# A change to a kernel

A Trainium2 kernel in raw Bass. Each change is traced through the code before it is run; then its result is given, and at the end why.

## The inputs

From the reference program:

~~~python
D_MODEL = 1024
BATCH = 1
SEQ = 128
DEPTH = 1
DEC_BATCH = 1
DEC_SEQ = 512
PAST_LEN = 256
GRID_W = 64
NA_HEADS = 8
HEAD_DIM = 64
NA_WIDTH = NA_HEADS * HEAD_DIM
WIN_ROWS = 8
WIN_COLS = 16
POOL_WINDOWS = (2, 4, 8, 16)
N_POOL_GROUPS = 4
POOL_GROUP_DIM = 128
POOL_WIDTH = N_POOL_GROUPS * POOL_GROUP_DIM
POOL_OUT_DIM = D_MODEL // N_POOL_GROUPS
N_EXPERTS = 16
CAPACITY_FACTOR = 2
D_EXPERT = 2752
N_MOD = 6
Q_BLOCK = 128
IN_WIDTH = 3 * NA_WIDTH + POOL_WIDTH + 2 * D_MODEL
EPS = 1e-6
NEG_INF = -1e30
kernel_name = "hybrid_na_pool_ecmoe_diffusion_step"
_drawn_inputs = setup_inputs
def setup_inputs(seed: int = 0) -> dict:
    key = jax.random.key(seed)
    ks = jax.random.split(key, 24)
    def nrm(k, shape, s):
        return jax.random.normal(k, shape, jnp.float32) * s
    return {
        'x_prompt': nrm(ks[0], (BATCH, SEQ, D_MODEL), 1.0),
        'x_sample': nrm(ks[1], (DEC_BATCH, DEC_SEQ, D_MODEL), 1.0),
        'cache_k': nrm(ks[2], (DEC_BATCH, DEPTH, PAST_LEN, NA_HEADS, HEAD_DIM), 1.0),
        'cache_v': nrm(ks[3], (DEC_BATCH, DEPTH, PAST_LEN, NA_HEADS, HEAD_DIM), 1.0),
        'c': nrm(ks[4], (DEC_BATCH, D_MODEL), 1.0),
        'c_ctx': nrm(ks[5], (D_MODEL,), 1.0),
        'norm1_g': 1.0 + nrm(ks[6], (DEPTH, D_MODEL), 0.02),
        'norm2_g': 1.0 + nrm(ks[7], (DEPTH, D_MODEL), 0.02),
        'w_ada': nrm(ks[8], (DEPTH, D_MODEL, N_MOD * D_MODEL), 0.5 * D_MODEL ** -0.5),
        'b_ada': nrm(ks[9], (DEPTH, N_MOD * D_MODEL), 0.02),
        'w_in': nrm(ks[10], (DEPTH, D_MODEL, IN_WIDTH), D_MODEL ** -0.5),
        'q_norm_g': 1.0 + nrm(ks[11], (DEPTH, HEAD_DIM), 0.02),
        'k_norm_g': 1.0 + nrm(ks[12], (DEPTH, HEAD_DIM), 0.02),
        'rpb': nrm(ks[13], (DEPTH, NA_HEADS, 2 * WIN_ROWS - 1, 2 * WIN_COLS - 1), 0.1),
        'w_att_proj': nrm(ks[14], (DEPTH, NA_WIDTH, D_MODEL), NA_WIDTH ** -0.5),
        'w_pool': nrm(ks[15], (DEPTH, N_POOL_GROUPS, POOL_GROUP_DIM, POOL_OUT_DIM), POOL_GROUP_DIM ** -0.5),
        'pool_scale': 1.0 + nrm(ks[16], (DEPTH, D_MODEL), 0.02),
        'w_out': nrm(ks[17], (DEPTH, D_MODEL, D_MODEL), D_MODEL ** -0.5),
        'w_router': nrm(ks[18], (DEPTH, D_MODEL, N_EXPERTS), D_MODEL ** -0.5),
        'w_gate_e': nrm(ks[19], (DEPTH, N_EXPERTS, D_MODEL, D_EXPERT), D_MODEL ** -0.5),
        'w_up_e': nrm(ks[20], (DEPTH, N_EXPERTS, D_MODEL, D_EXPERT), D_MODEL ** -0.5),
        'w_down_e': nrm(ks[21], (DEPTH, N_EXPERTS, D_EXPERT, D_MODEL), D_EXPERT ** -0.5),
    }
def setup_inputs(seed=0):
    import zlib
    import numpy as np
    out = dict(_drawn_inputs(seed))
    spreads = {}
    factors = {'cache_k': 5.817,
     'cache_v': 4.794,
     'norm1_g': 2.865,
     'norm2_g': 8.0,
     'q_norm_g': 8.0,
     'k_norm_g': 3.116,
     'rpb': 200.0,
     'pool_scale': 8.0}
    for name, (base, spread) in spreads.items():
        noise = np.random.default_rng([zlib.crc32(name.encode()), seed]).standard_normal(out[name].shape)
        drawn = base * np.exp(spread * noise) if base else spread * noise
        out[name] = __import__('jax').numpy.asarray(drawn.astype(out[name].dtype))
    for name, factor in factors.items():
        out[name] = (out[name] * factor).astype(out[name].dtype)
    return out
~~~

## The kernel

This version passes the check below. Parts that the changes do not touch are left out, as marked.

~~~python
from contextlib import ExitStack
import numpy as np
import concourse.bass as bass
from concourse import mybir
D = 1024
KD = D // 128
LAT, CTX = 512, 128
TOK = LAT + CTX
NT = TOK // 128
GRID_W, GRID_R = 64, 8
H, DH = 8, 64
PAST = 256
NE = 16
F = 2752
CAP_L, CAP_C = 2 * LAT // NE, 2 * CTX // NE
SLOTS = CAP_L + CAP_C
FC = 512
NCH = -(-F // FC)
NFB = -(-F // 128)
RING = 6
SLOT = KD * 512
PIECE = SLOT // 2
WBUF = 3
STREAM = 3
EPS = 1e-6
UNITS = 4 * H
WINDOW_BASE = (0, 8, 24, 32)
BIAS_VARIANT = (0, 1, 1, 2)
POOL_HALO = 8
ADA1 = [("ada", n) for n in range(4)]
QKV = [("in", 1), ("in", 0), ("in", 2)]
GATES = [("in", n) for n in range(3, 8)]
ADA2 = [("ada", n) for n in range(4, 12)]
TAIL = [("att", 0), ("out", 0), ("out", 1)]
CHUNKS = ADA1 + QKV + GATES + ADA2 + TAIL
C_QKV, C_GATES, C_ADA2, C_TAIL = 4, 7, 12, 20
USES = [len([i for i in range(len(CHUNKS)) if i % STREAM == s]) if s < STREAM else 0 for s in range(RING)]
def start(c):
    return 0 if c == 0 else F - (NCH - c) * FC
def width(c):
    return start(c + 1) - start(c) if c + 1 < NCH else FC
def fblocks(c):
    w = width(c)
    n = 128 if w % 128 == 0 else w // 2
    return [(f, n) for f in range(0, w, n)]
ORDER = [("gate", 0), ("up", 0)]
for _c in range(1, NCH):
    ORDER += [("gate", _c), ("up", _c), ("down", _c - 1)]
ORDER += [("down", NCH - 1)]
PIECES = []
for _j, (_kind, _c) in enumerate(ORDER):
    if _kind == "down":
        _n = len(fblocks(_c))
        PIECES += [(_j, _kind, _c, b, 2) for b in range(0, _n, 2)]
# ... lines 55 to 58 left out
NP = len(PIECES)
assert NP % WBUF == 0 and len(ORDER) % RING == 0
FIRST = {p[1:3]: min(i for i, q in enumerate(PIECES) if q[1:3] == p[1:3]) for p in PIECES}
LAST = {p[1:3]: max(i for i, q in enumerate(PIECES) if q[1:3] == p[1:3]) for p in PIECES}
SCALE_AT = 1
SCATTER_AT = 4
def step_kernel(nc, a, out):
    f32, f32r, u32 = mybir.dt.float32, mybir.dt.float32r, mybir.dt.uint32
    ALU = mybir.AluOpType
    ACT = mybir.ActivationFunctionType
    AX = mybir.AxisListType.X
# ... lines 70 to 80 left out
    NR = H * 15 * 31
    with ExitStack() as ctx:
        top = [-(-nc.sbuf_base // 64) * 64]
        def place(name, offset, shape, dt=f32):
            return nc.alloc_sbuf_tensor_at(name, shape, dt, offset=offset)
        def sb(name, shape, dt=f32):
            n = 4 * int(np.prod(shape[1:]))
            top[0] += -(-n // 32) * 32
            return place(name, top[0] - -(-n // 32) * 32, shape, dt)
        def sem(name):
            return ctx.enter_context(nc.semaphore(name))
        rpb_pad = nc.dram_tensor("rpb_pad", [1, NR + 32], f32, kind="Internal").ap()
        xn_rows = nc.dram_tensor("xn_rows", [TOK, D], f32, kind="Internal").ap()
# ... lines 94 to 115 left out
        x_rows = sb("x_rows", [SLOTS, D])
        xe_hi = sb("xe_hi", [128, KD, SLOTS], f32r)
        xe_lo = sb("xe_lo", [128, KD, SLOTS], f32r)
        hid = sb("hid", [SLOTS, 2, FC])
        hT_hi = sb("hT_hi", [128, 2, 4, SLOTS], f32r)
        hT_lo = sb("hT_lo", [128, 2, 4, SLOTS], f32r)
        y_f = sb("y_f", [128, D])
        y_hi = sb("y_hi", [SLOTS, D], f32r)
        y_lo = sb("y_lo", [SLOTS, D], f32r)
        back = sb("back", [SLOTS, TOK], f32r)
        iota = sb("iota", [SLOTS, TOK])
# ... lines 127 to 129 left out
        stream = [mixer[:, s * SLOT:(s + 1) * SLOT] for s in range(STREAM)]
        xe_f = y_f[:, 0:KD * SLOTS].rearrange("p (k s) -> p k s", s=SLOTS)
        def at(buf, start, *shape):
            n = 1
            for s in shape:
                n *= s
            v = buf[:, start:start + n]
            if len(shape) == 2:
                return v.rearrange("p (a b) -> p a b", b=shape[1])
            if len(shape) == 3:
                return v.rearrange("p (a b c) -> p a b c", b=shape[1], c=shape[2])
            return v
# ... lines 142 to 198 left out
        ps = ctx.enter_context(nc.psum_tensor("ps", [128, 8, 512], f32))
# ... lines 200 to 229 left out
        rows_saved = [sem("rows_saved0"), sem("rows_saved1")]
        gate2_ready, iota_loaded = sem("gate2_ready"), sem("iota_loaded")
        dve_step = sem("dve_step")
        hi_ready, lo_ready, pieces_used = sem("hi_ready"), sem("lo_ready"), sem("pieces_used")
        slots_refilled, gathers_begun = sem("slots_refilled"), sem("gathers_begun")
        place_ready, gathered, xe_turned = sem("place_ready"), sem("gathered"), sem("xe_turned")
        xe_scaled, xe_mod, xe_high, xe_ready = sem("xe_scaled"), sem("xe_mod"), sem("xe_high"), sem("xe_ready")
        silu_ready, h_done, h_turned = sem("silu_ready"), sem("h_done"), sem("h_turned")
        h_high, hT_ready = sem("h_high"), sem("hT_ready")
        y_scaled, y_high, y_ready = sem("y_scaled"), sem("y_high"), sem("y_ready")
        back_ready, scattered, added = sem("back_ready"), sem("scattered"), sem("added")
        block = ctx.enter_context(nc.Block())
        def chunk_read(i):
            if i < C_QKV:
                return mod_done, i + 1
            if i < C_GATES:
                return proj_done, NT * (i - C_QKV + 1)
            if i < C_ADA2:
                return gate_done, 4 * (i - C_GATES + 1)
            if i < C_TAIL:
                return mod_done, C_QKV + i - C_ADA2 + 1
            return (branches_done, KD) if i == C_TAIL else (out_done, NT)
        def chunk_slot(i):
            return stream[i % STREAM].rearrange("p (k n) -> p k n", n=512)
        def expert_dst(j):
            kind, c = ORDER[j]
            n = D if kind == "down" else width(c)
            blocks = len(fblocks(c)) if kind == "down" else KD
            return slots[j % RING][:, 0:blocks * n].rearrange("p (b n) -> p b n", n=n)
        def load_expert(eng, e, j, free_at=None):
            kind, c = ORDER[j]
            dst = expert_dst(j)
            if free_at is not None:
                eng.wait_ge(lo_ready, free_at)
                eng.sem_inc(slots_refilled, 1)
            if kind == "down":
                n = fblocks(c)[0][1]
                dst = dst[0:n]
                src = w_down[ds(e, 1), start(c):start(c) + width(c), :].rearrange("e (b p) n -> (e p) b n", p=n)
            else:
                w = w_gate if kind == "gate" else w_up
                src = w[ds(e, 1), :, :, start(c):start(c) + width(c)].rearrange("e p k f -> (e p) k f")
            eng.dma_start(dst, src).then_inc(slot_loaded[j % RING], 16)
        def arrived(e, j):
            return e * (16 * (len(ORDER) // RING)) + 16 * (USES[j % RING] + j // RING + 1)
        def piece_shape(p):
            j, kind, c, b0, nb = PIECES[p]
            return (fblocks(c)[0][1], nb * D) if kind == "down" else (128, nb * width(c))
        def piece(p):
            j, kind, c, b0, nb = PIECES[p]
            return expert_dst(j)[0:piece_shape(p)[0], b0:b0 + nb, :].rearrange("p b n -> p (b n)")
        def pieces_before(j):
            return len([p for p in PIECES if p[0] < j])
        @block.sync
        def _(sp):
            for r in range(GRID_R):
                sp.dma_start(x[r:128:GRID_R, 0:4, :], xs[r]).then_inc(x_loaded, 16)
            sp.dma_start(x[:, 4, :], a["x_prompt"][0]).then_inc(x_loaded, 16)
            for i, (kind, n) in enumerate(CHUNKS):
                if i >= STREAM:
                    sp.wait_ge(*chunk_read(i - STREAM))
                s = i % STREAM
                if kind == "att":
                    sp.dma_start(stream[s].rearrange("p (k n) -> p k n", n=D), w_att).then_inc(slot_loaded[s], 16)
                else:
                    w = {"ada": w_ada, "in": w_in, "out": w_out}[kind]
                    sp.dma_start(chunk_slot(i), w[:, :, n * 512:(n + 1) * 512]).then_inc(slot_loaded[s], 16)
                if i == 2:
                    sp.dma_start(k_past, a["cache_k"][0, 0].rearrange("(t p) h d -> p t (h d)", p=128)
                                 ).then_inc(past_loaded, 16)
                    sp.dma_start(v_past, a["cache_v"][0, 0].rearrange("(t p) h d -> p t (h d)", p=128)
                                 ).then_inc(past_loaded, 16)
                if i == C_QKV + 1:
                    sp.wait_ge(pad_written, 48)
                    for r in range(GRID_R):
                        for h in range(H):
                            src = bass.AP(rpb_pad.tensor, (h * 15 + 7 - r) * 31, [[1, 16], [31, GRID_R], [1, 48]])
                            sp.dma_start(rpb_wide[r:128:GRID_R, h], src).then_inc(wide_loaded, 16)
                if i == C_GATES + 1:
                    sp.wait_ge(bias_ready, 3)
                    sp.dma_start(w_pool, a["w_pool"][0].rearrange("g p n -> p g n")).then_inc(pool_loaded, 16)
            sp.wait_ge(gate_done, 20)
            sp.dma_start(w_router, a["w_router"][0].rearrange("(k p) n -> p k n", p=128)).then_inc(router_loaded, 16)
            sp.wait_ge(merged, KD)
            for j in (2, 3, 4, 5):
                load_expert(sp, 0, j)
            sp.wait_ge(out_done, NT)
            for j in (0, 1):
                load_expert(sp, 0, j)
            sp.wait_ge(best_ready, 1)
            sp.wait_ge(rows_saved[0], 16 * 3)
            sp.wait_ge(rows_saved[1], 16 * 2)
            sp.dma_start(iota[:, :], a["const_iota"]).then_inc(iota_loaded, 16)
            J = len(ORDER)
            with sp.Fori(0, NE - 1) as e:
                for j in range(RING, J + RING):
                    free_at = e * NP + pieces_before(j - RING + 1)
                    load_expert(sp, e + j // J, j % J, free_at)
            for j in range(RING, J):
                load_expert(sp, NE - 1, j, (NE - 1) * NP + pieces_before(j - RING + 1))
            sp.wait_ge(added, 1 + (NE + 1) * 2 * NT)
            for r in range(GRID_R):
                sp.dma_start(ys[r], x[r:128:GRID_R, 0:4, :]).then_inc(stored, 16)
            sp.dma_start(out["y_prompt"][0], x[:, 4, :]).then_inc(stored, 16)
            sp.wait_ge(stored, 16 * (GRID_R + 1 + 1))
            sp.wait_ge(kstate_stored, 16)
        @block.tensor
        def _(pe):
            mm, tr = nc.tensor.matmul, nc.tensor.transpose
            def chunk_arrived(i):
                pe.wait_ge(slot_loaded[i % STREAM], 16 * (i // STREAM + 1))
# ... lines 341 to 351 left out
            def modulation(i0, i1):
                for i in range(i0, i1):
                    chunk_arrived(i)
                    w = chunk_slot(i)
                    for b in range(4):
                        n = CHUNKS[i][1] * 4 + b
                        for k in range(KD):
                            last = mm(ps[:, 6, 2 * n:2 * n + 2], w[:, k, b * 128:(b + 1) * 128], condT[:, :, k],
                                      start=(k == 0), stop=(k == KD - 1))
                    last.then_inc(mod_done, 1)
# ... lines 362 to 400 left out
            NU = UNITS + 2
            for u in range(NU + 3):
# ... lines 403 to 427 left out
                if 2 <= u <= NU + 1:
                    m = u - 2
                    pe.wait_ge(probsT_ready, m + 1)
                    j = m // H
                    if m % H == 0 and j >= 2:
                        pe.wait_ge(att_scaled, j - 1)
                    if m < UNITS:
# ... lines 435 to 445 left out
                    last.then_inc(pv_done, 1)
                if u >= 3 and (u - 3) % H == H - 1 or u == NU + 2:
                    j = min((u - 3) // H, 4)
                    pe.wait_ge(att_scaled, j + 1)
# ... lines 450 to 535 left out
            def turn_gathered(e):
                pe.wait_ge(gathered, 16 * (e + 1))
                for d in range(KD):
                    last = tr(ps[:, d // 4 * 2, d % 4 * SLOTS:(d % 4 + 1) * SLOTS], x_rows[:, d * 128:(d + 1) * 128],
                              ident[0:SLOTS, 0:SLOTS])
                last.then_inc(xe_turned, 1)
            def turn_hidden(e, c):
                pe.wait_ge(h_done, e * NCH + c + 1)
                for b, (f, n) in enumerate(fblocks(c)):
                    last = tr(ps[0:n, 6, b * SLOTS:(b + 1) * SLOTS], hid[:, c % 2, f:f + n], ident[0:SLOTS, 0:SLOTS])
                last.then_inc(h_turned, 1)
            def scatter(e, i):
                pe.wait_ge(added, e * 2 * NT + i + 1)
                t, half = divmod(i, 2)
                for n, y in enumerate((y_hi, y_lo)):
                    last = mm(ps[:, 7, :], back[:, t * 128:(t + 1) * 128], y[:, half * 512:(half + 1) * 512],
                              start=(n == 0), stop=(n == 1))
                last.then_inc(scattered, 1)
            pe.wait_ge(gate2_ready, 1)
            turn_gathered(0)
            with pe.Fori(0, NE) as e:
                for p, (j, kind, c, b0, nb) in enumerate(PIECES):
                    hi, lo = w_hi[:, p % WBUF, :], w_lo[:, p % WBUF, :]
                    last_piece = p == LAST[kind, c]
                    if kind == "down":
                        if p == FIRST[kind, c]:
                            pe.wait_ge(hT_ready, e * NCH + c + 1)
                            if c == 0:
                                pe.wait_ge(y_scaled, e + 1)
                        kb = fblocks(c)[0][1]
                        first_of_all, last_of_all = c == 0 and b0 == 0, c == NCH - 1 and last_piece
                        pairs = [(hT_hi, hi), (hT_lo, hi)], [(hT_hi, lo)]
                        for part in range(2):
                            pe.wait_ge((hi_ready, lo_ready)[part], e * NP + p + 1)
                            for b in range(nb):
                                for half in range(2):
                                    for n, (h, w) in enumerate(pairs[part]):
                                        last = mm(ps[0:SLOTS, 4 + half, :], h[0:kb, c % 2, b0 + b, :],
                                                  w[0:kb, b * D + half * 512:b * D + (half + 1) * 512],
                                                  start=(first_of_all and part == 0 and b == 0 and n == 0),
                                                  stop=(last_of_all and part == 1 and b == nb - 1))
                    else:
                        bank, w0 = c % 2 + (2 if kind == "up" else 0), width(c)
                        if p == FIRST[kind, c]:
                            if c < 2:
                                pe.wait_ge(xe_ready, e + 1)
                            else:
                                pe.wait_ge(h_done, e * NCH + c - 1)
                        pairs = [(xe_hi, hi), (xe_lo, hi)], [(xe_hi, lo)]
                        for part in range(2):
                            pe.wait_ge((hi_ready, lo_ready)[part], e * NP + p + 1)
                            for b in range(nb):
                                for n, (h, w) in enumerate(pairs[part]):
                                    last = mm(ps[0:SLOTS, bank, 0:w0], h[:, b0 + b, :], w[:, b * w0:(b + 1) * w0],
                                              start=(b0 + b == 0 and part == 0 and n == 0),
                                              stop=(last_piece and part == 1 and b == nb - 1))
                    last.then_inc(pieces_used, 1)
                    if 0 <= p - SCATTER_AT < 2 * NT:
                        if p == SCATTER_AT:
                            pe.wait_ge(y_ready, e + 1)
                            pe.wait_ge(back_ready, e + 1)
                        scatter(e, p - SCATTER_AT)
                    if kind == "gate" and c >= 1 and last_piece:
                        turn_hidden(e, c - 1)
                    if (kind, c) == ("up", NCH - 1) and last_piece:
                        turn_gathered(e + 1)
                    if (kind, c) == ("down", NCH - 2) and last_piece:
                        turn_hidden(e, NCH - 1)
            pe.wait_ge(y_ready, NE + 1)
            pe.wait_ge(back_ready, NE + 1)
            for i in range(2 * NT):
                scatter(NE, i)
        @block.scalar
        def _(act):
            A = nc.scalar.activation
            pieces = [("c", 0), ("c_ctx", 8), ("norm1_g", 16), ("norm2_g", 24), ("pool_scale", 32), ("b_ada", 40)]
            for name, r in pieces:
                src = a[name] if name == "c_ctx" else a[name][0]
                act.dma_start(rows[r:r + src.shape[0] // 128, :], src.rearrange("(k p) -> k p", p=128)
                              ).then_inc(rows_loaded, 16)
            for i, name in enumerate(("q_norm_g", "k_norm_g")):
                for half in range(2):
                    act.dma_start(rows[88 + i:89 + i, half * DH:(half + 1) * DH], a[name]).then_inc(rows_loaded, 16)
            act.dma_start(keep[:, :], a["const_keep"]).then_inc(consts_loaded, 16)
            act.dma_start(misc[:, 4096:4544], a["const_mixer"]).then_inc(consts_loaded, 16)
            act.dma_start(kg_row, a["k_norm_g"].broadcast_to([128, DH])).then_inc(consts_loaded, 16)
            act.dma_start(rpb_pad[:, 16:16 + NR], rpb_flat).then_inc(pad_written, 16)
            act.dma_start(rpb_pad[:, 0:16], rpb_flat[:, 0:16]).then_inc(pad_written, 16)
            act.dma_start(rpb_pad[:, 16 + NR:32 + NR], rpb_flat[:, NR - 16:NR]).then_inc(pad_written, 16)
            act.wait_ge(x_loaded, 16 * (GRID_R + 1))
            for t in range(NT):
                A(xn[t % 2], x[:, t, :], ACT.Square, accum_out=ss1[:, t:t + 1]).then_inc(squared1, 1)
                act.wait_ge(squared1, t + 1)
            act.wait_ge(ms1_ready, 1)
            A(rs1, ss1, ACT.Sqrt).then_inc(root1, 1)
            act.wait_ge(vec_ready, 1)
            A(sigT, vecT[:, 0:2 * KD], ACT.Sigmoid).then_inc(cond_sig, 1)
            for t in range(NT):
                act.wait_ge(x_turned, t + 1)
                b = 2 * (t % 3)
                A(hT[:, :, t * 128:(t + 1) * 128].rearrange("p (a k) n -> p a k n", a=2),
                  ps[:, b:b + 2, :].rearrange("p a (k n) -> p a k n", n=128), ACT.Copy).then_inc(h_copied, 1)
            for t in range(2):
                act.wait_ge(past_turned, t + 1)
                A(kT[:, :, TOK + t * 128:TOK + (t + 1) * 128],
                  ps[:, 7 * t, :].rearrange("p (k n) -> p k n", n=128), ACT.Copy).then_inc(past_ready, 1)
            def turned_out(m):
                act.wait_ge(qk_turned, m + 1)
                dst = (kT, qT)[m // NT][:, :, m % NT * 128:(m % NT + 1) * 128]
                A(dst, ps[:, 4 + m % 2, :].rearrange("p (k n) -> p k n", n=128), ACT.Copy,
                  scale=gT[:, 0, 1 - m // NT:2 - m // NT]).then_inc(qkT_ready, 1)
            for i in range(3 * NT):
                act.wait_ge(proj_done, i + 1)
                if i < 2 * NT:
                    if i >= 2:
                        act.wait_ge(qk_ms, i - 1)
                    A(squares[i % 2], ps[:, i % 4, :], ACT.Square).then_inc(qk_squared, 1)
                    act.wait_ge(qk_ms, i + 1)
                    A(rs_qk[i % 2], ss_qk[i % 2], ACT.Sqrt).then_inc(qk_root, 1)
                else:
                    A(v_tok[:, i - 2 * NT, :], ps[:, i % 4, :], ACT.Copy).then_inc(v_copied, 1)
                if 1 <= i <= 2 * NT:
# ... lines 658 to 664 left out
            NU = UNITS + 2
# ... lines 666 to 692 left out
                      lat.rearrange("p (c r) -> p r c", r=GRID_R), ACT.Copy).then_inc(gate_copied, 1)
                    A(u_ctx[:, i, POOL_HALO:POOL_HALO + CTX], con, ACT.Copy).then_inc(gate_copied, 1)
                else:
                    g = (gaT if i < 12 else gbT)[:, (i - 4) % KD, :]
                    A(g[:, 0:LAT], lat, ACT.Sigmoid).then_inc(gate_copied, 1)
                    A(g[:, LAT:TOK], con, ACT.Sigmoid).then_inc(gate_copied, 1)
            for i in range(4):
                act.wait_ge(row_done, i + 1)
                A(gate1_row[:, i // 2, i % 2 * 512:(i % 2 + 1) * 512], ps[:, 7, :], ACT.Copy).then_inc(row_copied, 1)
            for t in range(NT):
                act.wait_ge(x2_ready, t + 1)
                A(square_junk, x[:, t, :], ACT.Square, accum_out=ss2[:, t:t + 1]).then_inc(squared2, 1)
                act.wait_ge(ms2_ready, t + 1)
                A(rs2[:, t:t + 1], ss2[:, t:t + 1], ACT.Sqrt).then_inc(root2, 1)
                act.wait_ge(xn2_ready, t + 1)
                act.dma_start(xn_rows[t * 128:(t + 1) * 128, :], xn2[t % 2]
                              ).then_inc(rows_saved[t % 2], 16)
            act.wait_ge(max2_ready, 1)
            A(aff, aff, ACT.Exp).then_inc(exp2_ready, 1)
            def high_columns(e):
                act.wait_ge(xe_mod, e + 1)
                A(xe_hi[:, :, :], xe_f, ACT.Copy).then_inc(xe_high, 1)
            def silu(e, c):
                act.wait_ge(pieces_used, WBUF + e * NP + LAST["gate", c] + 1)
                if c < 2:
                    act.wait_ge(h_turned, e * NCH + NCH)
                else:
                    act.wait_ge(h_turned, e * NCH + NCH + c - 1)
                A(hid[:, c % 2, 0:width(c)], ps[0:SLOTS, c % 2, 0:width(c)], ACT.Silu).then_inc(silu_ready, 1)
            def high_hidden(e, c):
                act.wait_ge(h_turned, e * NCH + NCH + c + 1)
                kb, nb = fblocks(c)[0][1], len(fblocks(c))
                A(hT_hi[0:kb, c % 2, 0:nb, :], ps[0:kb, 6, 0:nb * SLOTS].rearrange("p (b s) -> p b s", s=SLOTS),
                  ACT.Copy).then_inc(h_high, 1)
            def high_rows(e):
                act.wait_ge(y_scaled, e + 1)
                act.wait_ge(scattered, 2 * NT * (e + 1))
                A(y_hi[:, :], y_f[0:SLOTS, :], ACT.Copy).then_inc(y_high, 1)
            high_columns(0)
            with act.Fori(0, NE) as e:
                for p, (j, kind, c, b0, nb) in enumerate(PIECES):
                    if p == FIRST[kind, c]:
                        act.wait_ge(slot_loaded[j % RING], arrived(e, j))
                    act.wait_ge(pieces_used, e * NP + p + 1)
                    rows_, n = piece_shape(p)
                    A(w_hi[0:rows_, p % WBUF, 0:n], piece(p), ACT.Copy).then_inc(hi_ready, 1)
                    for cc in range(NCH):
                        if p == min(LAST["gate", cc] + 1, NP - 1):
                            silu(e, cc)
                        if cc < NCH - 1 and p == LAST["up", cc + 1]:
                            high_hidden(e, cc)
                    if p == SCALE_AT + 1:
                        high_rows(e)
                    if p == FIRST["down", NCH - 2] + 1:
                        high_columns(e + 1)
                high_hidden(e, NCH - 1)
            high_rows(NE)
        @block.vector
        def _(dve):
            V = nc.vector
            steps = [0]
            def then(ins):
                steps[0] += 1
                ins.then_inc(dve_step, 1)
                dve.wait_ge(dve_step, steps[0])
            dve.wait_ge(squared1, NT)
            V.tensor_scalar(ss1, ss1, 1.0 / D, EPS, ALU.mult, ALU.add).then_inc(ms1_ready, 1)
            dve.wait_ge(root1, 1)
            then(V.reciprocal(rs1, rs1))
            for t in range(NT):
                if t >= 2:
                    dve.wait_ge(x_turned, t - 1)
                V.tensor_scalar(xn[t % 2], x[:, t, :], rs1[:, t:t + 1], None, ALU.mult).then_inc(x_normed, 1)
                if t == 0:
                    dve.wait_ge(vec_done, 1)
                    V.tensor_copy(vecT[:, :], ps[:, 7, 0:90]).then_inc(vec_ready, 1)
                    dve.wait_ge(vec_ready, 1)
                    V.tensor_scalar(gT[:, 0, 0:1], vecT[:, 88:89], DH ** -0.5, None, ALU.mult)
                    V.tensor_copy(gT[:, 0, 1:2], vecT[:, 89:90])
                if t == 1:
                    dve.wait_ge(cond_sig, 1)
                    V.tensor_tensor(condT.rearrange("p a k -> p (a k)"), sigT, vecT[:, 0:2 * KD], ALU.mult
                                    ).then_inc(cond_ready, 1)
            b_ada = vecT[:, 40:88]
            dve.wait_ge(mod_done, C_QKV)
            then(V.tensor_tensor(modT[:, 0:16, :], ps[:, 6, 0:32].rearrange("p (n c) -> p n c", c=2),
                                 b_ada[:, 0:16].unsqueeze(2).broadcast_to([128, 16, 2]), ALU.add))
            then(V.scalar_tensor_tensor(scale1[:, :, :], modT[:, 8:16, :], 1.0,
                                        vecT[:, 16:24].unsqueeze(2).broadcast_to([128, 8, 2]), ALU.add, ALU.mult))
            dve.wait_ge(h_copied, NT)
            for k in range(KD):
                V.tensor_scalar(hT[:, k, 0:LAT], hT[:, k, 0:LAT], scale1[:, k, 0:1], modT[:, k, 0:1], ALU.mult, ALU.add)
                V.tensor_scalar(hT[:, k, LAT:TOK], hT[:, k, LAT:TOK], scale1[:, k, 1:2], modT[:, k, 1:2],
                                ALU.mult, ALU.add).then_inc(h_ready, 1)
            for i in range(2 * NT):
                dve.wait_ge(qk_squared, i + 1)
                then(V.tensor_reduce(ss_qk[i % 2], squares[i % 2].rearrange("p (h d) -> p h d", d=DH), AX, ALU.add))
                V.tensor_scalar(ss_qk[i % 2], ss_qk[i % 2], 1.0 / DH, EPS, ALU.mult, ALU.add).then_inc(qk_ms, 1)
                dve.wait_ge(qk_root, i + 1)
                then(V.reciprocal(rs_qk[i % 2], rs_qk[i % 2]))
                if i >= 2:
                    dve.wait_ge(qk_turned, i - 1)
                V.tensor_tensor(normed[i % 2].rearrange("p (h d) -> p h d", d=DH),
                                ps[:, i % 4, :].rearrange("p (h d) -> p h d", d=DH),
                                rs_qk[i % 2].unsqueeze(2).broadcast_to([128, H, DH]), ALU.mult).then_inc(qk_normed, 1)
                if i == NT - 1:
                    dve.wait_ge(qk_normed, NT)
                    V.tensor_tensor(k_state, normed[i % 2].rearrange("p (h d) -> p h d", d=DH),
                                    kg_row.unsqueeze(1).broadcast_to([128, H, DH]), ALU.mult).then_inc(kstate_ready, 1)
            NU = UNITS + 2
            dve.wait_ge(bias_ready, 3)
            def finish_tile(j):
                dve.wait_ge(pv_done, min(H * (j + 1), NU))
                sums = expsum[:, j * H:(j + 1) * H]
                then(V.reciprocal(inv_sum, sums))
                if j == 0:
                    dve.wait_ge(kstate_stored, 16)
                if j >= 2:
                    dve.wait_ge(att_turned, j - 1)
                V.tensor_tensor(att[j % 2].rearrange("p (h d) -> p h d", d=DH),
                                ps[:, 5 + j % 2, :].rearrange("p (h d) -> p h d", d=DH),
                                inv_sum.unsqueeze(2).broadcast_to([128, H, DH]), ALU.mult).then_inc(att_scaled, 1)
            def copy_turned(j):
                dve.wait_ge(att_turned, j + 1)
                V.tensor_copy(attT[:, :, j * 128:(j + 1) * 128],
                              ps[:, 7, :].rearrange("p (k n) -> p k n", n=128)).then_inc(attT_ready, 1)
            for u in range(NU):
# ... lines 820 to 826 left out
                else:
                    V.tensor_reduce(negmax_c[:, u - UNITS:H:2], s.rearrange("p (h n) -> p h n", n=128), AX, ALU.max,
                                    negate=True).then_inc(max_ready, 1)
                if u >= 10 and u % H == 2 and u < NU - 1:
                    finish_tile(u // H - 1)
                if u >= 12 and u % H == 5:
                    copy_turned(u // H - 1)
            finish_tile(3)
# ... lines 835 to 839 left out
            for g in range(4):
                dve.wait_ge(gate_copied, 2 * (g + 1))
                for u_set, L, order in ((u_lat, LAT, True), (u_ctx, CTX, False)):
# ... lines 843 to 858 left out
                    else:
                        dst, fi, ui = pooledT[:, g, LAT:TOK], f[:, c:c + L], u[:, c:c + L]
                    V.scalar_tensor_tensor(dst, fi, 1.0 / (2 << g), ui, ALU.mult, ALU.subtract).then_inc(pooled_ready, 1)
                    dve.wait_ge(pooled_ready, 2 * g + (1 if order else 2))
            dve.wait_ge(mod_done, C_QKV + len(ADA2))
# ... lines 864 to 908 left out
            then(V.tensor_reduce(rmax, logits, AX, ALU.max))
            V.tensor_tensor(aff, logits, rmax.unsqueeze(2).broadcast_to([128, NT, NE]), ALU.subtract
                            ).then_inc(max2_ready, 1)
            dve.wait_ge(exp2_ready, 1)
# ... lines 913 to 917 left out
            V.tensor_copy(affN[:, 0:LAT].rearrange("p (r c) -> p r c", c=GRID_W),
                          ps[0:NE, 7, :].rearrange("p (c r) -> p r c", r=GRID_R))
            then(V.tensor_copy(affN[:, LAT:TOK], ps[0:NE, 4, 0:CTX]))
            for o, m, s0, cap in ((0, LAT, 0, CAP_L), (LAT, CTX, CAP_L, CAP_C)):
                src, dst = affN[:, o:o + m], left[:, o:o + m]
                for n in range(s0, s0 + cap, 8):
                    then(V.max(best[:, n:n + 8], src))
                    V.max_index(found[:, n:n + 8], best[:, n:n + 8], src)
                    then(V.match_replace(dst, best[:, n:n + 8], src, -1.0))
                    src = dst
            lat = found[:, 0:CAP_L]
            then(V.tensor_scalar(found_col[:, 0:CAP_L], lat, GRID_W - 1, 3, ALU.bitwise_and, ALU.logical_shift_left))
            then(V.tensor_scalar(lat, lat, 6, None, ALU.logical_shift_right))
            then(V.tensor_tensor(lat, lat, found_col[:, 0:CAP_L], ALU.bitwise_or))
            then(V.tensor_copy(best_place, found))
            V.tensor_scalar(best_place[:, CAP_L:SLOTS], best_place[:, CAP_L:SLOTS], float(LAT), None, ALU.add
                            ).then_inc(best_ready, 1)
            for i in range(4):
                if i:
                    dve.wait_ge(row_done, 4 + i)
                cols = modT[:, 40 + i // 2 * 4:44 + i // 2 * 4, i % 2:i % 2 + 1]
                V.tensor_tensor(diag, ident.unsqueeze(1).broadcast_to([128, 4, 128]),
                                cols.broadcast_to([128, 4, 128]), ALU.mult).then_inc(diag_ready, 1)
                if i == 0:
                    dve.wait_ge(best_turned, 1)
                    V.memset(gates[:, 0:1], 0.0)
                    V.memset(places[:, NE:NE + 2], 0.0)
                    V.tensor_copy(gates[:, 1:NE + 1], ps[0:SLOTS, 5, 0:NE])
                    then(V.tensor_copy(places[:, 0:NE], ps[0:SLOTS, 5, NE:2 * NE]))
                    then(V.tensor_copy(places_int[:, :], places[:, :]))
                    V.tensor_copy(place_now[:, :], places_int[:, 0:1]).then_inc(place_ready, 1)
            dve.wait_ge(row_done, 8)
            dve.wait_ge(rows_saved[0], 16 * 3)
            dve.wait_ge(rows_saved[1], 16 * 2)
            V.tensor_copy(gate2_row[:, :].rearrange("p (a n) -> p a n", a=2), ps[0:SLOTS, 0:2, :]
                          ).then_inc(gate2_ready, 1)
            V.memset(ps[0:SLOTS, 4:6, :], 0.0).then_inc(pieces_used, WBUF)
            V.memset(back[:, :].bitcast(f32), 0.0).then_inc(back_ready, 1)
            dve.sem_inc(scattered, 2 * NT)
            dve.sem_inc(added, 1)
            dve.sem_inc(h_turned, NCH)
            def fit_columns(e):
                dve.wait_ge(xe_turned, e + 1)
                X = ps[:, 0:3:2, 0:4 * SLOTS].rearrange("p a (k s) -> p a k s", s=SLOTS)
                xe4 = xe_f.rearrange("p (a k) s -> p a k s", a=2)
                for s, (o, m) in enumerate(((0, CAP_L), (CAP_L, CAP_C))):
                    last = V.tensor_tensor(xe4[:, :, :, o:o + m], X[:, :, :, o:o + m],
                                           scale2[:, :, s:s + 1].rearrange("p (a k) o -> p a k o", a=2)
                                           .broadcast_to([128, 2, 4, m]), ALU.mult)
                last.then_inc(xe_scaled, 1)
                dve.wait_ge(xe_scaled, e + 1)
                for s, (o, m) in enumerate(((0, CAP_L), (CAP_L, CAP_C))):
                    last = V.tensor_tensor(xe_f[:, :, o:o + m], xe_f[:, :, o:o + m],
                                           modT[:, 24:32, s:s + 1].broadcast_to([128, 8, m]), ALU.add)
                last.then_inc(xe_mod, 1)
            def low_columns(e):
                dve.wait_ge(xe_high, e + 1)
                V.tensor_tensor(xe_lo[:, :, :], xe_f, xe_hi[:, :, :].bitcast(f32), ALU.subtract).then_inc(xe_ready, 1)
            def hidden(e, c):
                dve.wait_ge(pieces_used, WBUF + e * NP + LAST["up", c] + 1)
                dve.wait_ge(silu_ready, e * NCH + c + 1)
                h = hid[:, c % 2, 0:width(c)]
                V.tensor_tensor(h, h, ps[0:SLOTS, 2 + c % 2, 0:width(c)], ALU.mult).then_inc(h_done, 1)
            def low_hidden(e, c):
                dve.wait_ge(h_high, e * NCH + c + 1)
                kb, nb = fblocks(c)[0][1], len(fblocks(c))
                V.tensor_tensor(hT_lo[0:kb, c % 2, 0:nb, :],
                                ps[0:kb, 6, 0:nb * SLOTS].rearrange("p (b s) -> p b s", s=SLOTS),
                                hT_hi[0:kb, c % 2, 0:nb, :].bitcast(f32), ALU.subtract).then_inc(hT_ready, 1)
            def scale_rows(e):
                dve.wait_ge(pieces_used, WBUF + e * NP)
                dve.wait_ge(xe_ready, e + 1)
                V.scalar_tensor_tensor(y_f[0:SLOTS, :].rearrange("p (a n) -> p a n", a=2), ps[0:SLOTS, 4:6, :],
                                       gates[:, ds(e, 1)], gate2_row[:, :].rearrange("p (a n) -> p a n", a=2),
                                       ALU.mult, ALU.mult).then_inc(y_scaled, 1)
            def low_rows(e):
                dve.wait_ge(y_high, e + 1)
                V.tensor_tensor(y_lo[:, :], y_f[0:SLOTS, :], y_hi[:, :].bitcast(f32), ALU.subtract
                                ).then_inc(y_ready, 1)
            def add_back(e, i):
                dve.wait_ge(scattered, 2 * NT + e * 2 * NT + i + 1)
                t, half = divmod(i, 2)
                xt = x[:, t, half * 512:(half + 1) * 512]
                V.tensor_tensor(xt, xt, ps[:, 7, :], ALU.add).then_inc(added, 1)
            fit_columns(0)
            low_columns(0)
            dve.wait_ge(gathered, 16)
            V.tensor_copy(place_now[:, :], places_int[:, 1:2]).then_inc(place_ready, 1)
            dve.wait_ge(iota_loaded, 16)
            with dve.Fori(0, NE) as e:
                for p, (j, kind, c, b0, nb) in enumerate(PIECES):
                    rows_, n = piece_shape(p)
                    dve.wait_ge(hi_ready, e * NP + p + 1)
                    V.tensor_tensor(w_lo[0:rows_, p % WBUF, 0:n], piece(p), w_hi[0:rows_, p % WBUF, 0:n].bitcast(f32),
                                    ALU.subtract).then_inc(lo_ready, 1)
                    if p == SCALE_AT:
                        scale_rows(e)
                    if p == SCALE_AT + 1:
                        low_rows(e)
                    if 0 <= p - SCATTER_AT - 1 < 2 * NT:
                        add_back(e, p - SCATTER_AT - 1)
                    for cc in range(NCH):
                        if p == LAST["up", cc] + 1:
                            hidden(e, cc)
                        if cc < NCH - 1 and p == LAST["up", cc + 1]:
                            low_hidden(e, cc)
                    if p == SCATTER_AT + 2 * NT + 2:
                        V.tensor_scalar(back[:, :], iota[:, :], places[:, ds(e, 1)], None, ALU.is_equal
                                        ).then_inc(back_ready, 1)
                        dve.wait_ge(gathered, 16 * (e + 2))
                        V.tensor_copy(place_now[:, :], places_int[:, ds(e + 2, 1)]).then_inc(place_ready, 1)
                    if p == FIRST["down", NCH - 2]:
                        fit_columns(e + 1)
                    if p == FIRST["down", NCH - 2] + 1:
                        low_columns(e + 1)
                low_hidden(e, NCH - 1)
            scale_rows(NE)
            low_rows(NE)
            for i in range(2 * NT):
                add_back(NE, i)
        @block.gpsimd
        def _(pool):
            pool.wait_ge(wide_loaded, 16 * GRID_R * H)
            pool.wait_ge(consts_loaded, 48)
            for v in range(3):
                for h in range(H):
                    last = nc.gpsimd.tensor_tensor(
                        bias[:, v * H + h], rpb_wide[:, h, :, 8 * v:32 + 8 * v][:, :, ::-1].rearrange("p r c -> p c r"),
                        mask[:, v, :].unsqueeze(2).broadcast_to([128, 32, GRID_R]), ALU.add)
                last.then_inc(bias_ready, 1)
            pool.wait_ge(rows_saved[0], 16 * 3)
            pool.wait_ge(rows_saved[1], 16 * 2)
            def gather(e):
                pool.wait_ge(place_ready, e + 1)
                pool.sem_inc(gathers_begun, 1)
                nc.gpsimd.indirect_dma_start(
                    out=x_rows[:, :], out_offset=None, in_=xn_rows,
                    in_offset=bass.IndirectOffsetOnAxis(ap=place_now[:, 0:1], axis=0)).then_inc(gathered, 16)
            gather(0)
            with pool.Fori(0, NE) as e:
                pool.wait_ge(xe_turned, e + 1)
                gather(e + 1)
def _constants():
    keep = np.eye(128, dtype=np.float32)
    mixer = np.zeros((128, 448), np.float32)
    for v, (j, base) in enumerate(((0, 0), (1, 8), (3, 32))):
        qc = 16 * j + np.arange(128)[:, None] // 8
        kc = base + np.arange(32)[None, :]
        start = np.clip(qc - 8, 0, 48)
        mixer[:, v * 32:(v + 1) * 32] = np.where((kc >= start) & (kc < start + 16), 0.0, -1e30)
    fix = np.ones((4, 2, 8), np.float64)
    for g in range(4):
        w = 2 << g
        for i in range(8):
            fix[g, 0, i] = w / (i + w - w // 2 - max(i - w // 2, 0))
            fix[g, 1, i] = w / (min(i - 8 + w - w // 2, 0) - (i - 8 - w // 2))
    mixer[:, 96:160] = fix.reshape(1, 64)
    mixer[:, 160:288] = 1.0
    mixer[:, 288:288 + CAP_L] = 1.0
    mixer[:, 288 + SLOTS + CAP_L:288 + 2 * SLOTS] = 1.0
    iota = np.tile(np.arange(TOK, dtype=np.float32), (SLOTS, 1))
    return {"const_keep": keep, "const_mixer": mixer, "const_iota": iota}
_OUTS = {"y_prompt": (1, CTX, D), "y_sample": (1, LAT, D), "state_k": (CTX, H * DH), "state_v": (CTX, H * DH)}
def kernel(**inputs):
    import concourse.bacc as bacc
    from concourse.bass_utils import run_bass_kernel_spmd
    nc = bacc.Bacc("TRN2", target_bir_lowering=False, num_devices=1)
    arrays, a, out = {}, {}, {}
    inputs = {**inputs, "rpb": np.asarray(inputs["rpb"])[..., ::-1]}
    for name, v in {**inputs, **_constants()}.items():
        v = np.ascontiguousarray(v)
        arrays[f"in_{name}"] = v
        a[name] = nc.dram_tensor(f"in_{name}", v.shape, mybir.dt.from_np(v.dtype), kind="ExternalInput").ap()
    for name, shape in _OUTS.items():
        out[name] = nc.dram_tensor(f"out_{name}", shape, mybir.dt.float32, kind="ExternalOutput").ap()
    step_kernel(nc, a, out)
    r = run_bass_kernel_spmd(nc, [arrays], core_ids=[0]).results[0]
    state = (1, 1, CTX, H, DH)
    return (r["out_y_prompt"], r["out_y_sample"], r["out_state_k"].reshape(state), r["out_state_v"].reshape(state))
~~~

## The check

Each version is built for the chip and then run in the instruction-level simulator with its race detector on. The run must end, and the outputs must be finite and agree with the reference within bounds. A version can fail by a data race, a semaphore race, a deadlock, NaN or inf, wrong values, a read of memory that it has not written, or a refusal by the build. The simulator fills memory that was never written with NaN and refuses most reads of bytes that still belong to an earlier tile. The race detector takes semaphore waits and drains, with what follows from them, as order. Queue order serves between TensorE's matmuls and transposes, except in the row-tile case below; on another engine it does not order a compute instruction's write after an earlier compute instruction's read, whatever the distance. It also counts as data races, when nothing orders them, two engines on one PSUM bank and 32-partition quadrant, reads included; two matmuls from different row tiles of one tiling mode into one bank and quadrant; and two Pool instructions in which different Q7 cores both read or both write the same 16 partitions, the cores being counted from each operand's start partition. A wait on an engine's compute instruction covers its earlier compute instructions. Most reads of SBUF or PSUM bytes last written under another tensor's name are refused, padding included.

## Change 1, to the kernel above

~~~diff
--- before.py
+++ after.py
@@ -599,7 +599,7 @@
                         turn_hidden(e, c - 1)
                     if (kind, c) == ("up", NCH - 1) and last_piece:
                         turn_gathered(e + 1)
-                    if (kind, c) == ("down", NCH - 2) and last_piece:
+                    if p == FIRST["down", NCH - 2]:
                         turn_hidden(e, NCH - 1)
             pe.wait_ge(y_ready, NE + 1)
             pe.wait_ge(back_ready, NE + 1)
@@ -745,7 +745,8 @@
                         high_rows(e)
                     if p == FIRST["down", NCH - 2] + 1:
                         high_columns(e + 1)
-                high_hidden(e, NCH - 1)
+                    if p == FIRST["down", NCH - 1]:
+                        high_hidden(e, NCH - 1)
             high_rows(NE)
         @block.vector
         def _(dve):
@@ -970,9 +971,6 @@
                     last = V.tensor_tensor(xe_f[:, :, o:o + m], xe_f[:, :, o:o + m],
                                            modT[:, 24:32, s:s + 1].broadcast_to([128, 8, m]), ALU.add)
                 last.then_inc(xe_mod, 1)
-            def low_columns(e):
-                dve.wait_ge(xe_high, e + 1)
-                V.tensor_tensor(xe_lo[:, :, :], xe_f, xe_hi[:, :, :].bitcast(f32), ALU.subtract).then_inc(xe_ready, 1)
             def hidden(e, c):
                 dve.wait_ge(pieces_used, WBUF + e * NP + LAST["up", c] + 1)
                 dve.wait_ge(silu_ready, e * NCH + c + 1)
@@ -990,20 +988,15 @@
                 V.scalar_tensor_tensor(y_f[0:SLOTS, :].rearrange("p (a n) -> p a n", a=2), ps[0:SLOTS, 4:6, :],
                                        gates[:, ds(e, 1)], gate2_row[:, :].rearrange("p (a n) -> p a n", a=2),
                                        ALU.mult, ALU.mult).then_inc(y_scaled, 1)
-            def low_rows(e):
-                dve.wait_ge(y_high, e + 1)
-                V.tensor_tensor(y_lo[:, :], y_f[0:SLOTS, :], y_hi[:, :].bitcast(f32), ALU.subtract
-                                ).then_inc(y_ready, 1)
             def add_back(e, i):
                 dve.wait_ge(scattered, 2 * NT + e * 2 * NT + i + 1)
                 t, half = divmod(i, 2)
                 xt = x[:, t, half * 512:(half + 1) * 512]
                 V.tensor_tensor(xt, xt, ps[:, 7, :], ALU.add).then_inc(added, 1)
             fit_columns(0)
-            low_columns(0)
+            dve.wait_ge(iota_loaded, 16)
             dve.wait_ge(gathered, 16)
             V.tensor_copy(place_now[:, :], places_int[:, 1:2]).then_inc(place_ready, 1)
-            dve.wait_ge(iota_loaded, 16)
             with dve.Fori(0, NE) as e:
                 for p, (j, kind, c, b0, nb) in enumerate(PIECES):
                     rows_, n = piece_shape(p)
@@ -1012,8 +1005,6 @@
                                     ALU.subtract).then_inc(lo_ready, 1)
                     if p == SCALE_AT:
                         scale_rows(e)
-                    if p == SCALE_AT + 1:
-                        low_rows(e)
                     if 0 <= p - SCATTER_AT - 1 < 2 * NT:
                         add_back(e, p - SCATTER_AT - 1)
                     for cc in range(NCH):
@@ -1028,11 +1019,9 @@
                         V.tensor_copy(place_now[:, :], places_int[:, ds(e + 2, 1)]).then_inc(place_ready, 1)
                     if p == FIRST["down", NCH - 2]:
                         fit_columns(e + 1)
-                    if p == FIRST["down", NCH - 2] + 1:
-                        low_columns(e + 1)
-                low_hidden(e, NCH - 1)
+                    if p == FIRST["down", NCH - 1]:
+                        low_hidden(e, NCH - 1)
             scale_rows(NE)
-            low_rows(NE)
             for i in range(2 * NT):
                 add_back(NE, i)
         @block.gpsimd
@@ -1045,6 +1034,7 @@
                         bias[:, v * H + h], rpb_wide[:, h, :, 8 * v:32 + 8 * v][:, :, ::-1].rearrange("p r c -> p c r"),
                         mask[:, v, :].unsqueeze(2).broadcast_to([128, 32, GRID_R]), ALU.add)
                 last.then_inc(bias_ready, 1)
+            G = nc.gpsimd
             pool.wait_ge(rows_saved[0], 16 * 3)
             pool.wait_ge(rows_saved[1], 16 * 2)
             def gather(e):
@@ -1053,10 +1043,21 @@
                 nc.gpsimd.indirect_dma_start(
                     out=x_rows[:, :], out_offset=None, in_=xn_rows,
                     in_offset=bass.IndirectOffsetOnAxis(ap=place_now[:, 0:1], axis=0)).then_inc(gathered, 16)
+            def low_columns(e):
+                pool.wait_ge(xe_high, e + 1)
+                G.tensor_tensor(xe_lo[:, :, :], xe_f, xe_hi[:, :, :].bitcast(f32), ALU.subtract).then_inc(xe_ready, 1)
+            def low_rows(e):
+                pool.wait_ge(y_high, e + 1)
+                G.tensor_tensor(y_lo[:, :], y_f[0:SLOTS, :], y_hi[:, :].bitcast(f32), ALU.subtract
+                                ).then_inc(y_ready, 1)
             gather(0)
             with pool.Fori(0, NE) as e:
                 pool.wait_ge(xe_turned, e + 1)
                 gather(e + 1)
+                low_columns(e)
+                low_rows(e)
+            low_columns(NE)
+            low_rows(NE)
 def _constants():
     keep = np.eye(128, dtype=np.float32)
     mixer = np.zeros((128, 448), np.float32)
~~~

### Trace

1. Hunks in order.
 - PE: `turn_hidden(e, NCH - 1)` moves from the last to the first piece of down NCH-2 (PSUM bank 6, `h_done`, `h_turned`).
 - ACT: `high_hidden(e, NCH - 1)` moves from after the piece loop to the first piece of down NCH-1 (bank 6, `hT_hi`, `h_high`).
 - DVE: the definitions and calls of `low_columns` and `low_rows` go (`xe_lo`, `y_lo`, `xe_ready`, `y_ready`, waits on `xe_high` and `y_high`).
 - DVE: the `iota_loaded` wait moves ahead of the second `place_now` copy.
 - DVE: `low_hidden(e, NCH - 1)` moves to the first piece of down NCH-1.
 - Pool: `G` is added, `low_columns` and `low_rows` are defined, called after `gather(e + 1)` in each trip and once more after the loop.

2. Numbers. NCH = 6; width(0) = 192, the others 512; SLOTS = 80. Down 0 has one piece and down 1 to 5 two each, since `range(0, _n, 2)` runs over 2 or 4 blocks. The gate/up split is in left-out lines; a `PIECE` of 2048 floats holds 4 blocks of 512, or all 8 of 192. That gives NP = 2 + 20 + 11 = 33, a multiple of WBUF = 3 as asserted. Indices: gate5 25,26; up5 27,28; down4 29,30; down5 31,32; down3 23,24. If the left-out split differs, the order of kinds used below stays.

3. Can the earlier `turn_hidden(e, 5)` hang? It follows p = 29 on PE and waits `h_done >= 6e+6`. DVE runs `hidden(e, 5)` at p = 29, after `lo_ready` of that piece. It needs `pieces_used >= 3+33e+29`, so PE piece 28, and `silu_ready >= 6e+6`. `silu(e, 5)` is on ACT at p = 27, needing gate5's pieces and `h_turned >= 6e+10`, the turn of c = 3, done after p = 20. After piece 28 PE runs `turn_gathered(e+1)`, which needs `gathered >= 16(e+2)`, examined in step 6. None of these depends on something behind piece 29, so no cycle appears here.

4. Does the earlier turn overwrite bank 6 while c = 4 is still read there? ACT's `high_hidden(e, 4)` and DVE's `low_hidden(e, 4)` are the readers, and `low_hidden` waits `h_high` before incrementing `hT_ready` to 6e+5. PE executes `pe.wait_ge(hT_ready, e * NCH + c + 1)` with c = 4 at p = 29, before the moved turn. Both readers are finished, so neither data nor bank conflicts.

5. Do the moved hidden copies overwrite operands in use, or stall?
 - At p = 31 ACT has waited `pieces_used >= 33e+32`; with the initial 3 this means piece 28 is complete. `high_hidden(e, 5)` writes half 1 of `hT_hi`, last read by down3 at 23,24; down4 reads half 0.
 - It waits `h_turned >= 6e+12`, given by PE after piece 29, whose hi and lo parts were issued before.
 - On DVE, `low_hidden(e, 5)` at p = 31 needs `h_high >= 6e+6`, given by ACT at p = 31 after `hi_ready` for 31.
 - PE at p = 31 waits `hT_ready >= 6e+6`, given there. ACT at p = 32 needs piece 30 complete, which does not need that value.
 - The next use of bank 6, `turn_hidden(e+1, 0)`, follows PE's wait at p = 31. The suspicion ends here.

6. Can the Pool's queue block itself? Trip 0: `xe_turned >= 1` comes from `turn_gathered(0)`. `gather(1)` needs `place_ready >= 2`, which DVE gives after `fit_columns(0)`, `iota_loaded` and `gathered >= 16`. SP loads iota after `best_ready` and `rows_saved`, none needing Pool's new work. `low_columns(0)` needs `xe_high >= 1`, from ACT before its loop. `low_rows(0)` needs `y_high >= 1`: ACT p = 2, after `scale_rows(0)` at DVE p = 1, which waits `xe_ready >= 1`, just given by Pool.
 Middle trip e = 7: `gather(8)` needs `place_ready >= 9`, set at DVE p = 16 of trip 6 once `gathered >= 128`, that is `gather(7)`, issued in Pool trip 6 ahead of its low steps. `low_columns(7)` follows `xe_high >= 8`, ACT p = 30 of trip 6, which needs `fit_columns(7)` at DVE p = 29.
 Last: Pool trip 15 issues `gather(16)`, needed by `turn_gathered(16)`; then `low_columns(16)` waits `xe_high >= 17` and `low_rows(16)` waits `y_high >= 17` from `high_rows(16)`. `scale_rows(16)` waits `xe_ready >= 17`. Counts reach 17 on both semaphores, matching `NE + 1` on PE.

7. Is `xe_lo` written by Pool while PE reads it? `low_columns(e+1)` follows `xe_high`, hence `xe_mod`, hence `xe_turned >= e+2`. PE increments that after up5's last piece, and matmuls complete in program order. The old `xe_lo` is no longer needed then.

8. `xe_f` is a view of `y_f`; can DVE overwrite it while Pool subtracts?
 - Pool's `xe_f` read against `scale_rows`: `dve.wait_ge(xe_ready, e + 1)` stands before that write. It also covers ACT's read, since Pool waited `xe_high`.
 - Pool's `y_f` read in `low_rows(e)` against `fit_columns(e+1)`: Pool gives `y_ready`, PE waits it at p = 4 before scattering, DVE waits `scattered` in add_back at p = 5 to 14, and fit comes at p = 29. The removed `y_high` wait is replaced by this chain.
 - `y_hi` and `y_lo`: `high_rows(e+1)` waits `scattered >= 2*NT*(e+2)`, with the initial 10 meaning all of scatter(e), which in turn followed `y_ready`. Pool's next `y_lo` write follows `y_high`.
 - `xe_hi`: the next `high_columns` follows PE's gate pieces, which waited `xe_ready`. Each reuse has a chain.

9. Pool legality. Operands `xe_f`, `xe_hi`, `xe_lo`, `y_f`, `y_hi`, `y_lo` are all SBUF; the Trainium skill bars GpSimd only from PSUM, and `low_hidden`, whose input is `ps`, remains on DVE. Every operand starts at partition 0, so the same core owns the same 16 partitions in both instructions. Output is f32r from f32 inputs in an ordinary elementwise subtract; the Trainium skill does not say whether Pool may write f32r, and no printed line forbids it. Values are the same fp32 difference.

10. First reads and overlays. `xe_f` and `xe_hi` are written by DVE and ACT under the same names before Pool's wait on `xe_high`. Any older use of the bytes of `xe_lo` by DVE is covered because `xe_mod` follows DVE's earlier instructions. `low_rows` covers 80 partitions, all written by `scale_rows` and `high_rows`.

11. Weighing. No fault was met. The riskiest new access is Pool's read of `y_f` beside DVE's rewrites of it, closed by `dve.wait_ge(xe_ready, e + 1)` and by the `y_ready`–`scattered` chain. What remains open is the f32r output on Pool. The forecast is a pass.

Verdict before the run: it passes the check (chance of passing: 86 in 100).

### Result

The version passed the check.

## Why change 1 passed

A near version deadlocked:

~~~text
DeadlockException: Deadlock detected!
simulate(): machine quiescent with 17 timeline(s) still parked — deadlock:
  core 0 I-2940: parked on SemWait { wait: SyncWait { sync_type: semaphore, id: 199, ant_name: Some("y_ready"), wait_mode: sem_ge_imm, wait_value: Some(17), wait_reg: None }, receive_overhead_ns: 12 }
  core 0 I-3644: parked on SemWait { wait: SyncWait { sync_type: semaphore, id: 197, ant_name: Some("y_scaled"), wait_mode: sem_ge_imm, wait_value: Some(17), wait_reg: None }, receive_overhead_ns: 4 }
[cut]
~~~

From that version to this one:

~~~diff
--- before.py
+++ after.py
@@ -1057,4 +1057,5 @@
                 low_columns(e)
                 low_rows(e)
+            low_columns(NE)
             low_rows(NE)
 def _constants():
~~~

The place most easily broken is the tail. `xe_f` is a view of `y_f`, so `scale_rows` waits `dve.wait_ge(xe_ready, e + 1)` before it overwrites `y_f`, and the final `scale_rows(NE)` therefore needs `xe_ready` at 17. The change moves the increment of `xe_ready` to Pool, whose loop calls `low_columns(e)` only for 0 to 15. That makes 16 increments; `low_columns(NE)` after the loop gives the 17th. No matmul uses that last `xe_lo`; only its increment is needed. In the passing kernel DVE's `low_columns(0)` plus `low_columns(e + 1)` in each of 16 trips gave 17.

The near version lacks `low_columns(NE)`. DVE then stops in `scale_rows(NE)` and `y_scaled` stays at 16. The message shows a wait on `y_scaled` for 17 (likely ACT in `high_rows(NE)`) and one on `y_ready` for 17 (likely PE after its loop). Pool's `low_rows(NE)` likely waits on `y_high`; its entry, and DVE's on `xe_ready`, are not among the printed ones. The deciding rule, that a wait needs its full count, comes from the code and fits the message.

During the loop `y_f` is guarded by that same `xe_ready` wait and by the chain `y_ready`, `scattered`, `fit_columns(e + 1)`.

The trace in hindsight. The forecast was right. Step 6 decided it: it carried the counts to the last trip and named `low_columns(16)` and `scale_rows(16)`, which waits `xe_ready >= 17`; step 8 closed the `xe_f`/`y_f` reuse. Step 6 is loose at "matching `NE + 1` on PE": of the two semaphores PE waits for 17 only on `y_ready`, while its largest wait on `xe_ready` is 16; the wait for `xe_ready` at 17 is DVE's in `scale_rows(16)`. Step 5 is false at "ACT p = 32 needs piece 30 complete": the wait is `pieces_used >= 33e+33`, and with the initial 3 that is 33e+30 pieces, so piece 29; its conclusion stands. The result settles the doubt of step 9: the build and simulator accepted a Pool subtract with f32r output; nothing about the chip follows from that. Step 2 rested on the left-out gate/up split, which the asserted multiple of 3 only supports.

To carry over. When a step that signals a semaphore moves to another engine's loop, recount its increments over the prologue, loop and tail against the largest wait. Keep a tail call whose data nobody reads if a buffer-reuse wait still needs its increment.
